# A change to a kernel

A Trainium2 kernel in raw Bass. Each change is traced through the code before it is run; then its result is given, and at the end why.

## The inputs

From the reference program:

~~~python
D_MODEL = 2048
BATCH = 1
SEQ = 256
DEPTH = 1
D_MIX = D_MODEL
HEAD_DIM = 128
ATT_HEADS = (D_MIX // 2) // HEAD_DIM
D_ATT = ATT_HEADS * HEAD_DIM
D_RNN = D_MIX - D_ATT
RNN_BLOCKS = 8
RNN_BLOCK = D_RNN // RNN_BLOCKS
CONV_WIDTH = 4
LRU_C = 8.0
Q_BLOCK = 128
COL_Q = 0
COL_K = COL_Q + D_ATT
COL_V = COL_K + D_ATT
COL_F = COL_V + D_ATT
COL_RX = COL_F + ATT_HEADS
COL_RG = COL_RX + D_RNN
D_IN_PROJ = COL_RG + D_RNN
N_GROUPS = 4
EXPERTS_PER_GROUP = 8
N_EXPERTS = N_GROUPS * EXPERTS_PER_GROUP
TOP_K_INNER = 2
D_EXPERT = D_MODEL // 8
D_PLE = 256
FORGET_BIAS_INIT = 2.0
EPS = 1e-6
N_HEADS_DIFF = 6
N_HEADS_MOBA = 4
N_HEADS_DIL = 6
N_SELF_HEADS = N_HEADS_DIFF + N_HEADS_MOBA + N_HEADS_DIL
W_DIFF = N_HEADS_DIFF * HEAD_DIM
W_MOBA = N_HEADS_MOBA * HEAD_DIM
W_DIL = N_HEADS_DIL * HEAD_DIM
MIX_WIDTH = W_DIFF + W_MOBA + W_DIL
DIFF_QK_DIM = HEAD_DIM // 2
MOBA_BLOCK = 256
MOBA_TOPK = 3
MOBA_Q_CHUNK = 64
DIL_PAIRS = ((128, 1), (512, 4), (2048, 16))
N_MEM = 256
def setup_inputs(seed=0):
    out = dict(first_inputs(seed))
    for name, value in second_inputs(seed + 1).items():
        if name != "x":
            out[name + "_2"] = value
    return out
def setup_inputs(seed=0):
    import zlib
    import numpy as np
    out = dict(_drawn_inputs(seed))
    spreads = {}
    factors = {'mix_norm': 3.053,
     'q_norm': 5.334,
     'k_norm': 5.74,
     'b_rec_gate': 8.0,
     'b_in_gate': 8.0,
     'ple_norm': 8.0,
     'g_mix_2': 3.879,
     'diff_lambda_2': 5.557,
     'diff_subln_2': 6.719,
     'g_cross_2': 8.0,
     'g_mem_2': 8.0,
     'g_ffn_2': 4.649,
     'conv_b_2': 31.081,
     'g_final_2': 7.756}
    for name, (base, spread) in spreads.items():
        noise = np.random.default_rng([zlib.crc32(name.encode()), seed]).standard_normal(out[name].shape)
        drawn = base * np.exp(spread * noise) if base else spread * noise
        out[name] = __import__('jax').numpy.asarray(drawn.astype(out[name].dtype))
    for name, factor in factors.items():
        out[name] = (out[name] * factor).astype(out[name].dtype)
    return out
~~~

## The kernel

This version passes the check below. Parts that the changes do not touch are left out, as marked.

~~~python
import math
from contextlib import ExitStack
import numpy as np
import concourse.bass as bass
from concourse import mybir
F32 = mybir.dt.float32
F32R = mybir.dt.float32r
BF16 = mybir.dt.bfloat16
I32 = mybir.dt.int32
ALU = mybir.AluOpType
ACT = mybir.ActivationFunctionType
AX_X = mybir.AxisListType.X
P = 128
S = 256
# ... lines 15 to 17 left out
HEADS1 = 8
# ... lines 19 to 88 left out
    def at(self, k=0, div=1, mul=1):
        v = (self.n + k) // div * mul
        if self.i is None:
            return v
        assert self.per % div == 0
        turn = self.per // div * mul
        return self.i * turn + (v - self.start * turn)
def program(nc, I, out):
    ctx = ExitStack()
    with ctx:
        def sb(name, shape, dt=F32):
            return ctx.enter_context(nc.sbuf_tensor(name, shape, dt))
        def sem(name):
            return ctx.enter_context(nc.semaphore(name))
# ... lines 103 to 122 left out
        def at(name, kb, shape, dt=F32):
            off = int(kb * 1024)
            assert off + (2 if dt == BF16 else 4) * int(np.prod(shape[1:])) <= size, (name, off, shape, size)
            return nc.alloc_sbuf_tensor_at(name, shape, dt, offset=base + off)
        raw = at("raw", 0, [P, RING, CHUNK])
        wlo = at("wlo", 0, [P, RING, CHUNK], F32R)
        whi = at("whi", 32, [P, RING, CHUNK], F32R)
        mw = at("mw", 0, [P, 2 * RING, CHUNK])
        ring_w = [mw[:, g:g + 4, :] for g in GROUP]
        xhl = at("xhl", 64, [P, 2, KT, S], F32R)
        xh, xl = xhl[:, 0, :, :], xhl[:, 1, :, :]
        xp = at("xp", 64, [P, KT, PACK])
        junk_f = at("junk_f", 66, [P, TT, 1536])
        ring_size = 96 * 1024
        base, size = base + ring_size, size - ring_size
        hs = at("hs", 0, [P, TT, D])
        junk_ra = at("junk_ra", 57, [P, 1536])
        junk_la = at("junk_la", 63, [P, 512])
        junk_lv = at("junk_lv", 47, [P, 512])
        junk_rv = at("junk_rv", 41, [P, 1536])
        diag = at("diag", 91.5, [P, TT, P])
        rowR = at("rowR", 90.125, [P, S])
        qk1 = at("qk1", 0, [P, 16, S])
        sq1 = at("sq1", 16, [P, 16, S])
        v1 = at("v1", 16, [P, TT, 1024])
        rxp = at("rxp", 32, [P, RNN_T, 4 + S])
        a_t = at("a_t", 32, [P, RNN_T, S])
        rxc = at("rxc", 41, [P, RNN_T, S])
        gel = at("gel", 49, [P, RNN_T, S])
        r_t = at("r_t", 57, [P, RNN_T, S])
        i_t = at("i_t", 65, [P, RNN_T, S])
        w_rec = at("w_rec", 73, [P, RNN_T, P])
        w_ing = at("w_ing", 77, [P, RNN_T, P])
# ... lines 156 to 161 stand in the diff
        turn = at("turn", 49, [P, 2, 4, P], F32R)
        inv = at("inv", 53, [P, 512])
        inv_l = at("inv_l", 53, [P, 512], F32R)
        inv_h = at("inv_h", 55, [P, 512], F32R)
        o1 = at("o1", 0, [P, 2, HEADS1, S], F32R)
        rnn_h = at("rnn_h", 32, [P, RNN_T, S], F32R)
        rnn_l = at("rnn_l", 49, [P, RNN_T, S], F32R)
        den = at("den", 76, [P, 2, 512])
        z_f = at("z_f", 69, [8, S])
        z_n = at("z_n", 70, [8, S])
        z_y = at("z_y", 71, [8, S])
        z_z = at("z_z", 72, [8, S])
        z_q = at("z_q", 57, [8, S])
        z_s = at("z_s", 58, [8, S])
        z_1 = at("z_1", 59, [8, S])
        t1 = [at("sneg1", 57, [P, 2, 512]), at("e1", 61, [P, 2, 512]), at("pt1", 65, [P, 2, 512])]
        rt_raw = at("rt_raw", 73, [P, KT * N_ROUTER + 92])
        rt_hi = at("rt_hi", 76, [P, KT * N_ROUTER + 92], F32R)
        rt_lo = at("rt_lo", 79, [P, KT * N_ROUTER + 92], F32R)
        lgT = at("lgT", 16, [P, S])
        lg = at("lg", 17, [P, TT, N_ROUTER])
        comb = at("comb", 18, [P, TT, N_EXPERTS])
        oh1 = at("oh1", 18.5, [P, TT, N_EXPERTS])
        oh2 = at("oh2", 19, [P, TT, N_EXPERTS])
        em = at("em", 19.5, [P, TT, N_EXPERTS])
        key = at("key", 20, [P, TT, N_EXPERTS])
        desc = at("desc", 20.5, [P, TT, N_EXPERTS])
        desc4 = at("desc4", 21, [P, TT, N_GROUPS])
        g_sh = at("g_sh", 21.25, [P, TT, N_GROUPS])
# ... lines 191 to 262 left out
        zero = at("zero", 44, [P, S])
        junk_c = at("junk_c", 48, [P, TT, D])
        FA = FF_T - 2
        ah = at("ah", 0, [P, FA, S], F32R)
        al = at("al", FA, [P, FA, S], F32R)
        gpad = at("gpad", 2 * FA, [P, 2, 2 + S])
        cv = at("cv", 2 * FA + 2.0625, [P, 2, S])
        af = at("af", 2 * FA + 4.0625, [P, 2, S])
        gfin = at("gfin", 2 * FA, [P, D])
        acc = [ctx.enter_context(nc.psum_tensor(f"acc{b}", [P, 1024], F32)) for b in range(2)]
        tp = [ctx.enter_context(nc.psum_tensor(f"tp{b}", [P, 512], F32)) for b in range(2)]
        ps = [ctx.enter_context(nc.psum_tensor(f"ps{b}", [P, 512], F32)) for b in range(2)]
        wide_banks = dict(score=[acc[b][:, k * 512:(k + 1) * 512] for b in range(2) for k in range(2)], probs=tp, outs=ps)
        beside_blocks = dict(score=ps, probs=tp[0:1], outs=tp[1:2])
        frev_d = nc.dram_tensor("frev_d", (N_SELF, 384), F32, kind="Internal").ap()
        skew_d = nc.dram_tensor("skew_d", (N_SELF, P, 384), F32, kind="Internal").ap()
        raw_in = [sem(f"raw_in{r}") for r in range(RING)]
        hi_ready, lo_ready = sem("hi_ready"), sem("lo_ready")
        chunk_used = sem("chunk_used")
        acc_free = [sem(f"acc_free{b}") for b in range(2)]
        act_step, dve_step = sem("act_step"), sem("dve_step")
        x_in = [sem(f"x_in{i}") for i in range(4)]
        vec_in, ident_in = sem("vec_in"), sem("ident_in")
        small_in, lam_in, gates_in, late_in = sem("small_in"), sem("lam_in"), sem("gates_in"), sem("late_in")
        consts = sem("consts")
        n_ss0, n_ss1, n_rms = sem("n_ss0"), sem("n_ss1"), sem("n_rms")
        n_inv, n_diag, n_early = sem("n_inv"), sem("n_diag"), sem("n_early")
        fin_scaled = sem("fin_scaled")
        y_half, w_last = sem("y_half"), sem("w_last")
# ... lines 292 to 297 stand in the diff
        la_ready, a_ready, lru_q, lru_root, gel_ready = (sem(n) for n in
                                                         ("la_ready", "a_ready", "lru_q", "lru_root", "gel_ready"))
        sq_ready, ms_mm, ms_root, qk_ready = sem("sq_ready"), sem("ms_mm"), sem("ms_root"), sem("qk_ready")
        inv_ready, inv_hi, inv_lo, inv_mm = (sem(n) for n in ("inv_ready", "inv_hi", "inv_lo", "inv_mm"))
        rnn_ready, rnn_hi, rnn_lo = sem("rnn_ready"), sem("rnn_hi"), sem("rnn_lo")
        s_mm, s_max, s_exp, p_ready = sem("s_mm"), sem("s_max"), sem("s_exp"), sem("p_ready")
        pt_mm, pt_copy, o_mm, o_hi, o_lo = sem("pt_mm"), sem("pt_copy"), sem("o_mm"), sem("o_hi"), sem("o_lo")
        o_sq = sem("o_sq")
        rt_in, rt_split, rt_mm, rt_copy, rt_tp, rt_read, rt_e = (sem(n) for n in
                                                                 ("rt_in", "rt_split", "rt_mm", "rt_copy", "rt_tp", "rt_read", "rt_e"))
        silu_ready, hid_ready, hid_lo = sem("silu_ready"), sem("hid_ready"), sem("hid_lo")
        moe_in, xh_ready, xl_ready, packed_ready = (sem(n) for n in ("moe_in", "xh_ready", "xl_ready", "packed_ready"))
        taken_ready, rank_mm, slots_ready = sem("taken_ready"), sem("rank_mm"), sem("slots_ready")
        t_done = sem("t_done")
        x_copied = sem("x_copied")
        t_read = [sem(f"t_read{b}") for b in range(3)]
        last_done, last_added = sem("last_done"), sem("last_added")
        w_in_g = [sem(f"w_in_g{r}") for r in range(len(GROUP) + 2)]
        w_used = sem("w_used")
        w_ready, y_hi, y_ready = sem("w_ready"), sem("y_hi"), sem("y_ready")
        ov_list, ov_in, ov_pe, ov_act, ov_dve = (sem(n) for n in ("ov_list", "ov_in", "ov_pe", "ov_act", "ov_dve"))
        p_in, pT_ready, gate_ready = sem("p_in"), sem("pT_ready"), sem("gate_ready")
        half_done = sem("half_done")
        b_mm, b_f, b_out, b_rows, b_in = (sem(n) for n in ("b_mm", "b_f", "b_out", "b_rows", "b_in"))
        mem_in, km_ready, vm_ready, qc_ready = sem("mem_in"), sem("km_ready"), sem("vm_ready"), sem("qc_ready")
        cv_ready, sil2, af_ready, a_hi, a_lo = (sem(n) for n in ("cv_ready", "sil2", "af_ready", "a_hi", "a_lo"))
        rt_pad = sem("rt_pad")
        ple_prod, conv2 = sem("ple_prod"), sem("conv2")
        gf_in, fin_ready, out_done = sem("gf_in"), sem("fin_ready"), sem("out_done")
# ... lines 327 to 494 left out
        def _(pool):
# ... lines 496 to 508 left out
            pool.dma_start(f_raw[:, 0:KT * 8], I["w_f"]).then_inc(late_in, 16)
            pool.dma_start(negsel[:, :, :], I["negsel"]).then_inc(late_in, 16)
            pool.dma_start(causal[:, :], I["causal"]).then_inc(late_in, 16)
# ... lines 512 to 516 left out
            pool.wait_ge(o_lo, HEADS1)
# ... lines 518 to 530 left out
            pool.wait_ge(o_mm, HEADS1 + 1)
# ... lines 532 to 539 left out
        M1 = HEADS1
        M2 = sum(comps2)
        def operands2(u, c):
            q, k = tiles2(u)
            if u < N_DIFF:
                part = slice(64 * c, 64 * c + 64)
                return qk2[part, q, :], qk2[part, k, :]
# ... lines 547 to 554 left out
        AT = [dict(units=HEADS1, comps=[1] * HEADS1, causal=True, m0=0, u0=0, t=t1, held=2, **beside_blocks),
              dict(units=N_SELF, comps=comps2, causal=True, m0=M1, u0=HEADS1, t=t2, held=2, **beside_blocks),
              dict(units=N_MEM_HEADS, comps=[1] * N_MEM_HEADS, causal=False, m0=M1 + M2, u0=HEADS1 + N_SELF, t=t3, held=4,
# ... lines 558 to 585 left out
        def _(pe):
# ... lines 587 to 589 left out
            def three(o, wh, wl, ah_, al_, first, last, weights_stationary):
# ... lines 591 to 593 left out
                for j, (w, a) in enumerate(pairs):
                    lhsT, rhs = (w, a) if weights_stationary else (a, w)
                    mm = pe.matmul(o, lhsT, rhs, start=first and j == 0, stop=last and j == 2, skip_group_check=True)
# ... lines 597 to 608 left out
            def both_terms(out, wh, wl, ahl, k, first, last, tiles):
                for ct in range(tiles):
                    pe.matmul(out(ct).rearrange("p (m n) -> p m n", m=2), wh[:, ct * P:ct * P + P], ahl[:, :, k, :], start=first,
                              stop=False, skip_group_check=True)
                for ct in range(tiles):
                    mm = pe.matmul(out(ct)[:, S:2 * S], wl[:, ct * P:ct * P + P], ahl[:, 0, k, :], start=False, stop=last,
                                   skip_group_check=True)
# ... lines 616 to 684 left out
            def spread_rows():
                pe.wait_ge(n_diag, spreads.n + 1)
                for t in range(TT):
                    mm = pe.matmul(ps[1][:, t * P:t * P + P], mean[:, :], diag[:, t, :], start=True, stop=True,
                                   skip_group_check=True)
                mm.then_inc(n_spread, 1)
                spreads.n += 1
            def run_in(count):
                for _ in range(count):
                    pe.matmul(ps[0][:, 0:P], mean[:, :], mean[:, :], start=True, stop=True, skip_group_check=True)
# ... lines 695 to 724 left out
            def scored(a, s, operands, scores_extra=None):
                A = AT[a]
                for c in range(A["comps"][s]):
# ... lines 728 to 733 left out
                    for t, (c0, c1, _) in enumerate(spans(A)):
                        w = c1 - c0
                        mm = pe.matmul(o[:, c0:c1], q[:, t * P:t * P + P], k[:, 0:w], start=True,
                                       stop=scores_extra is None, skip_group_check=True)
# ... lines 738 to 750 left out
            def valued(a, u, v):
# ... lines 752 to 758 left out
                if A["causal"]:
                    pe.matmul(o[:, 0:S], v(0), pt[:, 0:S], start=True, stop=False, skip_group_check=True)
                    mm = pe.matmul(o[:, P:S], v(1), pt[:, S:S + P], start=False, stop=True, skip_group_check=True)
                else:
                    pe.matmul(o[:, 0:S], v(0), pt[:, 0:S], start=True, stop=False, skip_group_check=True)
                    mm = pe.matmul(o[:, 0:S], v(1), pt[:, S:2 * S], start=False, stop=True, skip_group_check=True)
# ... lines 765 to 789 left out
            for t in range(RNN_T):
                if t >= 2:
                    pe.wait_ge(gate_read, t - 1)
                pe.matmul(ps[t % 2][:, 0:S], w_rec[:, t, :], rxc[:, t, :], start=True, stop=True, skip_group_check=True)
                pe.matmul(ps[t % 2][:, S:2 * S], w_ing[:, t, :], rxc[:, t, :], start=True, stop=True,
                          skip_group_check=True).then_inc(gate_mm, 1)
# ... lines 796 to 804 left out
                           k == 0, k == KT - 1, True)
            mm.then_inc(f_done, 1)
            pe.wait_ge(gate_read, RNN_T)
            def qk_means(b):
                pe.wait_ge(sq_ready, 2 * b + 2)
                for j in range(4):
                    g = 4 * b + j
                    mm = pe.matmul(ps[0][32 * j:32 * j + 32, :], pick[:, 31 - b:63 - b],
                                   sq1[:, 2 * g:2 * g + 2, :].rearrange("p a b -> p (a b)"), start=b == 0, stop=b == 1,
                                   skip_group_check=True)
                if b == 1:
                    mm.then_inc(ms_mm, 1)
            def qk_spread(i):
                if i == 0:
                    pe.wait_ge(inv_lo, 1)
                if i >= 2:
                    pe.wait_ge(qk_ready, i - 1)
                g = QK_ORDER[i]
                pe.matmul(ps[i % 2][:, :], turn[:, g // 4, g % 4, :], inv_h[:, :], start=True, stop=False, skip_group_check=True)
                pe.matmul(ps[i % 2][:, :], turn[:, g // 4, g % 4, :], inv_l[:, :], start=False, stop=True,
                          skip_group_check=True).then_inc(inv_mm, 1)
            def means(c):
                if c in (1, 3):
                    qk_means(c // 2)
            def spreads_on(c):
                if c == 0:
                    qk_spread(0)
                if c < 7:
                    qk_spread(c + 1)
            tokens(current, before=means)
# ... lines 835 to 842 stand in the diff
                    c = rg.n % 4
                    if c == 0:
                        rg_out.append(take())
                    feature_chunk(rg_out[-1], xhl, c)
                    rg.n += 1
            pe.wait_ge(qk_ready, 8)
            attend(0, lambda u, c: (qk1[:, u, :], qk1[:, HEADS1 + u, :]),
                   lambda u: lambda kt: v1[:, kt, u * P:u * P + P], minus_c, rg_blocks)
            def mix1(k):
                if k < HEADS1:
                    return o1[:, 0, k, :], o1[:, 1, k, :]
                return rnn_h[:, k - HEADS1, :], rnn_l[:, k - HEADS1, :]
            def mix1_ready(c):
                if c < HEADS1 // 2:
                    pe.wait_ge(o_lo, 2 * c + 2)
                else:
                    pe.wait_ge(rnn_lo, 1 if c < KT // 2 - 1 else 2)
            added1 = added_before(0)
            def beside_mix(c):
                if c < MADE1:
                    added1(c)
                    norm_step(h, norms.n, c)
            tokens(mix1, before=mix1_ready)
            tokens(mix1)
            tokens(mix1)
            tokens(mix1, before=beside_mix)
            before = leading(h, added1, rows=False, made=MADE1, begin=3)
            pe.wait_ge(rt_split, 1)
            for k in range(KT):
# ... lines 872 to 886 left out
            pe.matmul(ps[0][:, 0:32], tri_b[:, :], taken[:, 0, :], start=True, stop=True, skip_group_check=True)
            pe.matmul(ps[0][:, 32:64], ones_b[:, :], taken[:, 0, :], start=True, stop=False, skip_group_check=True)
            pe.matmul(ps[0][:, 32:64], tri_b[:, :], taken[:, 1, :], start=False, stop=True, skip_group_check=True)
            pe.matmul(ps[0][:, 64:96], ones_b[:, :], taken[:, 0, :], start=True, stop=False, skip_group_check=True)
            pe.matmul(ps[0][:, 64:96], ones_b[:, :], taken[:, 1, :], start=False, stop=True,
                      skip_group_check=True).then_inc(rank_mm, 1)
# ... lines 893 to 901 left out
            def gather(kt):
# ... lines 903 to 905 left out
                for m in range(2 * TT):
                    mm = pe.matmul(o[:, :], x_k[m // TT][:, m % TT, kt, :], g_pack[:, m % TT, :], start=m == 0,
                                   stop=m == 2 * TT - 1, skip_group_check=True)
                mm.then_inc(t_done, 1)
            def scatter(g, k):
# ... lines 911 to 914 left out
                pe.matmul(o[:, :], GT[:, g % 2, q], yh[:, cs], start=True, stop=False, skip_group_check=True)
                pe.matmul(o[:, :], GT[:, g % 2, q], yl[:, cs], start=False, stop=True, skip_group_check=True).then_inc(t_done, 1)
            def transpose(g):
# ... lines 918 to 922 left out
                for t in range(TT):
                    mm = pe.matmul(o[:, S + t * P:S + (t + 1) * P], G[:, t, pair_cols(g)], ident_b[:, :], start=True,
                                   stop=True, skip_group_check=True)
                mm.then_inc(t_done, 1)
            def weights():
                o = use()
                for g in range(PAIRS):
                    for m in range(3 * TT):
                        mm = pe.matmul(o[:, 2 * g:2 * g + 2], G[:, m % TT, pair_cols(g)], c3[:, m // TT, m % TT, 2 * g:2 * g + 2],
                                       start=m == 0, stop=m == 3 * TT - 1, skip_group_check=True)
                mm.then_inc(t_done, 1)
            def gate_up(g, i):
# ... lines 935 to 946 left out
                for k in range(8):
                    for e in range(2):
                        r = slice(64 * e, 64 * e + 64)
                        x_e = xg_turn[g % 2][:, c % 2 * 8 + k, r] if g else xg_first[c % 2][:, k, r]
                        mm = pe.matmul((up_out(g) if c // 2 else ps[0][:, 0:256])[r, :], x_e,
                                       w[:, 2 * e + k // 4, k % 4 * 256:(k % 4 + 1) * 256], start=c % 2 == 0 and k == 0,
                                       stop=c % 2 == 1 and k == 7, skip_group_check=True)
                mm.then_inc(w_used, 1)
            def last_scatter(k):
# ... lines 956 to 962 left out
                pe.matmul(last_sum[k], GT[:, (PAIRS - 1) % 2, q], yh[:, cs], start=True, stop=False, skip_group_check=True)
                pe.matmul(last_sum[k], GT[:, (PAIRS - 1) % 2, q], yl[:, cs], start=False, stop=True,
                          skip_group_check=True).then_inc(last_done, 1)
            def overflow():
                pe.wait_ge(ov_list, 1)
                count = pe.value_load(over_i[0:1, 0:1], min_val=0, max_val=MAX_OVER)
                with pe.If(count > 0):
# ... lines 970 to 978 left out
                    with pe.Fori(0, count) as i:
                        for m in range(4):
                            o = ((ps[0], ps[1]), (acc[1][:, 0:512], acc[1][:, 512:1024]))[m // 2]
                            pe.wait_ge(ov_in, i * OV_IN + (16 * m + 16))
                            for q in range(PACK // P):
                                c = q % 2 * 256 + m % 2 * P
                                for k in range(KT):
                                    mm = pe.matmul(o[q // 2][:, c:c + P], xp[:, k, q * P:(q + 1) * P], ov_w[:, k, :],
                                                   start=k == 0, stop=k == KT - 1, skip_group_check=True)
                            mm.then_inc(ov_pe, 1)
                        pe.wait_ge(ov_dve, i * OV_DVE + 1)
                        for m in range(2):
                            for q in range(PACK // P):
                                mm = pe.matmul(tp[0][:, m * S:(m + 1) * S], ov_hid[:, q, m * P:(m + 1) * P], ov_gt[:, q, :],
                                               start=q == 0, stop=q == PACK // P - 1, skip_group_check=True)
# ... lines 994 to 997 left out
                        for k in range(8):
# ... lines 999 to 1002 left out
                            for m in range(2):
                                mm = pe.matmul(acc[0][:, k % 2 * 512:k % 2 * 512 + 512],
                                               hid_o[:, m * S + k % 2 * P:m * S + k % 2 * P + P],
                                               w2[:, m * 1024 + k // 2 % 2 * 512:m * 1024 + k // 2 % 2 * 512 + 512], start=m == 0, stop=m == 1,
                                               skip_group_check=True)
                            mm.then_inc(ov_pe, 1)
                        pe.wait_ge(ov_dve, i * OV_DVE + OV_DVE)
            def down(g, j):
# ... lines 1011 to 1017 left out
                for c in range(2):
                    if step == N_STEPS - 1 and c == 1:
                        pe.wait_ge(w_last, 32)
                    for b in range(2):
                        for e in range(2):
                            r = slice(64 * e, 64 * e + 64)
                            n5 = slice(b * 512, b * 512 + 512)
                            mm = pe.matmul(acc[c][r, n5], hid_t[:, j, r], w[:, 2 * e + c, n5], start=j == 0, stop=j == 1,
                                           skip_group_check=True)
# ... lines 1027 to 1082 left out
            def mixed_chunk(c):
# ... lines 1084 to 1087 left out
                else:
                    pe.wait_ge(o_lo, HEADS1 + 2 * c + 2)
# ... lines 1090 to 1114 left out
            def beside_heads(s, half):
                g = s - NORM2
                if half == 0 and 0 <= g < N_DIFF // 2:
# ... lines 1118 to 1120 left out
                    pe.matmul(ps[(m + 1) % 2][:, :], mean[:, :], qk2[:, N_DIFF + 2 * g:N_DIFF + 2 * g + 2, :].rearrange("p a b -> p (a b)"),
                              start=True, stop=True, skip_group_check=True).then_inc(ms_mm, 1)
# ... lines 1123 to 1164 left out
            tokens(heads3, 2, lambda c: pe.wait_ge(o_lo, HEADS1 + N_SELF + 2 * c + 2))
# ... lines 1166 to 1187 left out
        def _(act):
# ... lines 1189 to 1193 left out
            def split(k):
# ... lines 1195 to 1200 left out
                act.activation(whi[:, m % RING, :], raw[:, m % RING, :], ACT.Copy).then_inc(hi_ready, 1)
# ... lines 1202 to 1205 left out
            def own(ins):
                ins.then_inc(act_step, 1)
                steps.n += 1
# ... lines 1209 to 1226 left out
            def norm_part(hi, g):
                k = norms.n
                act.wait_ge(n_tp, 8 * k + g + 1)
                for j in range(2):
                    kt = 2 * g + j
                    o = act.activation(hi[:, kt, :], tp[g % 2][:, j * S:(j + 1) * S], ACT.Copy,
# ... lines 1233 to 1261 left out
            def copied(a, u):
# ... lines 1263 to 1268 left out
                act.activation(pt[:, u % A["held"], 0:w], bank(A, "probs", u)[:, 0:w], ACT.Copy).then_inc(pt_copy, 1)
# ... lines 1270 to 1275 left out
                        outputs(s - 3)
                    beside(s, 0)
                    if 1 <= s <= N:
                        copied(a, s - 1)
                    beside(s, 1)
                outputs(N - 1)
            act.wait_ge(consts, 1)
            act.activation(warm[:, :], eps[:, :], ACT.Copy)
            act.wait_ge(vec_in, 16)
            def first_splits(g):
                if g == 1:
                    split(0)
                    split(1)
                elif g in (3, 5):
                    split(g // 2 + 1)
                elif g == 7:
                    consume(1)
            norm_parts(xh, first_splits)
            consume(3)
            for i in range(4):
                act.wait_ge(x_in[i], 32)
            norm_rows(h, hs[:, 0, :])
            consume(4)
            consume(8)
            bl.n += 4
            act.wait_ge(lam_y, 1)
            act.activation(lru_t[:, 1, :], lru_t[:, 0, :], ACT.Exp, scale=-1.0).then_inc(lam_e, 1)
            act.wait_ge(lam_dot, 2)
            act.activation(lam[:, 2:4], lam[:, 0:2], ACT.Exp).then_inc(lam_e, 1)
            act.wait_ge(late_in, 48)
# ... lines 1306 to 1311 stand in the diff
                act.activation(r_t[:, t, :], ps[t % 2][:, 0:S], ACT.Sigmoid, bias=col(V_BREC + t))
                act.activation(i_t[:, t, :], ps[t % 2][:, S:2 * S], ACT.Sigmoid, bias=col(V_BIN + t)).then_inc(gate_read, 1)
            def decay(b):
                two_t = slice(2 * b, 2 * b + 2)
                act.wait_ge(la_ready, b + 1)
                act.activation(a_t[:, two_t, :], r_t[:, two_t, :], ACT.Exp, scale=-1.0)
                act.activation(r_t[:, two_t, :], r_t[:, two_t, :], ACT.Tanh).then_inc(a_ready, 1)
            def root(b):
                two_t = slice(2 * b, 2 * b + 2)
                act.wait_ge(lru_q, b + 1)
                act.activation(r_t[:, two_t, :], r_t[:, two_t, :], ACT.Sqrt).then_inc(lru_root, 1)
            def squares(b):
                for c in range(2):
                    act.wait_ge(acc_free[bl.n % 2], bl.n // 2 + 1)
                    bl.n += 1
                act.activation(sq1[:, 4 * b:4 * b + 4, :], qk1[:, 4 * b:4 * b + 4, :], ACT.Square).then_inc(sq_ready, 1)
            act.wait_ge(b_out, 16)
            consume(4)
            squares(0)
            decay(0)
            consume(4)
            root(0)
            decay(1)
            consume(4)
            squares(1)
            root(1)
            consume(4)
            decay(2)
            consume(4)
            squares(2)
            root(2)
            decay(3)
            consume(4)
            root(3)
            squares(3)
            consume(4)
            act.wait_ge(f_abs, 1)
            act.activation(z_y[:, :], z_n[:, :], ACT.Exp, scale=-1.0).then_inc(f_y, 1)
            act.wait_ge(ms_mm, 1)
            act.activation(inv[:, :], ps[0][:, :], ACT.Sqrt, bias=eps[:, 0:1]).then_inc(ms_root, 1)
            consume(2)
            act.wait_ge(inv_ready, 1)
            act.activation(inv_h[:, :], inv[:, :], ACT.Copy).then_inc(inv_hi, 1)
            consume(10)
            bl.n += 2
            def out1(u):
                act.wait_ge(o_mm, u + 1)
                act.activation(o1[:, 0, u, :], bank(AT[0], "outs", u)[:, 0:S], ACT.Copy).then_inc(o_hi, 1)
            def gelu(tiles, blocks):
                for _ in range(blocks):
                    act.wait_ge(acc_free[bl.n % 2], bl.n // 2 + 1)
                    bl.n += 1
                act.activation(gel[:, tiles, :], gel[:, tiles, :], ACT.Gelu_apprx_tanh).then_inc(gel_ready, 1)
            def rg_blocks(s, half):
                consume(FILL1[s] - 1 if half else 1)
                if half and s == HEADS1:
                    gelu(slice(0, 6), 3)
            attend(0, out1, rg_blocks)
            act.wait_ge(rnn_ready, 1)
            act.activation(rnn_h[:, 0:6, :], gel[:, 0:6, :], ACT.Copy).then_inc(rnn_hi, 1)
            gelu(slice(6, 8), 1)
            act.wait_ge(rnn_ready, 2)
            act.activation(rnn_h[:, 6:8, :], gel[:, 6:8, :], ACT.Copy).then_inc(rnn_hi, 1)
            consume(8)
            act.wait_ge(rt_in, 16)
            act.wait_ge(rt_pad, 1)
            act.activation(rt_hi[:, :], rt_raw[:, :], ACT.Copy).then_inc(rt_e, 1)
            consume(8)
            act.wait_ge(p_in, 16)
            act.activation(pT_h[:, :, :], pT[:, :, :], ACT.Copy).then_inc(rt_e, 1)
# ... lines 1382 to 1395 left out
            act.activation(lgT[:, :], ps[0][:, 0:S], ACT.Copy).then_inc(rt_copy, 1)
            def embedded(b):
                act.wait_ge(chunk_used, n.n + 1)
                act.activation(upb[:, :, b * 512:(b + 1) * 512], acc[bl.n % 2][:, :].rearrange("p (t n) -> p t n", t=TT),
                               ACT.Copy).then_inc(acc_free[bl.n % 2], 1)
# ... lines 1401 to 1403 left out
            for half in range(2):
                ks = slice(8 * half, 8 * half + 8)
                for t in range(TT):
                    act.activation(x_hi[:, t, ks, :], h[:, t, :].rearrange("p (q k) -> p k q", k=KT)[:, ks, :], ACT.Copy,
# ... lines 1408 to 1416 left out
            def gathered(kt):
                act.wait_ge(t_done, tu.n + 1)
                b = tu.n % 3
                act.activation(xp[:, kt, :], slots_tp[b][:, :], ACT.Copy, scale=gain_q[:, kt:kt + 1]).then_inc(t_read[b], 1)
                tu.n += 1
            def evict(g):
                act.wait_ge(w_ready, 1)
                act.wait_ge(w_used, STEPS * (g + 1))
                for b in range(2):
                    act.activation(yh[:, b * 1024:(b + 1) * 1024], acc[b][:, :], ACT.Copy,
                                   scale=w_slot[:, g:g + 1]).then_inc(y_hi, 1)
            def transposed(g):
                b = tu.n % 3
                act.wait_ge(t_done, tu.n + 1)
                act.activation(hid_t[:, :, :].rearrange("p a b -> p (a b)"), slots_tp[b][:, 0:S], ACT.Copy).then_inc(hid_lo, 1)
                act.activation(GT[:, g % 2, :], slots_tp[b][:, S:2 * S], ACT.Copy).then_inc(t_read[b], 1)
# ... lines 1433 to 1435 left out
            def copies(dst, first, ks):
                for e in range(2):
                    act.activation(dst[:, :, e * SLOTS:(e + 1) * SLOTS], xp[:, ks, bass.ds(first[e], SLOTS)],
                                   ACT.Copy).then_inc(x_copied, 1)
# ... lines 1440 to 1450 left out
            def overflow():
                act.wait_ge(ov_list, 1)
                count = act.value_load(over_i[0:1, 0:1], min_val=0, max_val=MAX_OVER)
                with act.If(count > 0):
                    after_uses(act, BEFORE_LAST)
                    for k in range(2):
                        act.wait_ge(ov_pe, 1)
                        act.activation(ov_gt[:, 2 * k:2 * k + 2, :].rearrange("p a b -> p (a b)"), tp[k][:, :], ACT.Copy,
# ... lines 1459 to 1485 left out
            def evict_last():
                for k in range(4):
# ... lines 1488 to 1491 left out
                    act.activation(yh[:, k * 512:(k + 1) * 512], acc[k // 2][:, k % 2 * 512:k % 2 * 512 + 512], ACT.Copy,
# ... lines 1493 to 1526 left out
            def out2(u):
                q, k = tiles2(u)
                act.wait_ge(o_mm, HEADS1 + u + 1)
                if u < N_DIFF:
                    act.wait_ge(o_lo, HEADS1 + u + 1)
                    act.activation(qk2[:, k, :], qk2[:, q, :], ACT.Square).then_inc(o_sq, 1)
                else:
                    act.activation(qkr[:, k, :], bank(AT[1], "outs", u)[:, 0:S], ACT.Copy).then_inc(o_hi, 1)
            def beside_heads(s, half):
# ... lines 1536 to 1541 left out
                if half == 0 and 1 <= g <= N_DIFF // 2:
                    act.wait_ge(qk_ready, 8 + g)
                    act.activation(qkr[:, N_DIFF + 2 * g - 2:N_DIFF + 2 * g, :], qk2[:, 2 * g - 2:2 * g, :], ACT.Copy).then_inc(rnn_hi, 1)
# ... lines 1545 to 1558 left out
            def out3(u):
                act.wait_ge(o_mm, HEADS1 + N_SELF + u + 1)
                act.activation(hh_[:, u, :], bank(AT[2], "outs", u)[:, 0:S], ACT.Copy).then_inc(o_hi, 1)
# ... lines 1562 to 1576 left out
            def hidden2(dst, first=False):
# ... lines 1578 to 1590 left out
                act.activation(dst, af[:, :, :], ACT.Copy).then_inc(a_hi, 1)
# ... lines 1592 to 1619 left out
            act.activation(h[:, 1, 0:1536], h[:, 1, 0:1536], ACT.Copy,
                           scale=rstd2[:, (rows.n - 1) % 2, 1:2]).then_inc(fin_scaled, 1)
        @block.vector
        def _(dve):
# ... lines 1624 to 1628 left out
            def split(k):
# ... lines 1630 to 1633 left out
                dve.tensor_tensor(wlo[:, m % RING, :], raw[:, m % RING, :], whi[:, m % RING, :],
                                  ALU.subtract).then_inc(lo_ready, 1)
# ... lines 1636 to 1639 left out
            def own(ins):
                ins.then_inc(dve_step, 1)
                steps.n += 1
            def mine():
                dve.wait_ge(dve_step, steps.at())
# ... lines 1645 to 1695 left out
            def norm_part(hi, lo, g):
                k = norms.n
                dve.wait_ge(n_hi, 8 * k + g + 1)
                for j in range(2):
                    kt = 2 * g + j
                    o = dve.scalar_tensor_tensor(lo[:, kt, :], tp[g % 2][:, j * S:(j + 1) * S],
                                                 col(V_GAIN + k * KT + kt), hi[:, kt, :], ALU.mult, ALU.subtract)
# ... lines 1703 to 1761 left out
                    if s < N and comps[s] == 2:
                        finish(A, s, first[s], e, sneg)
                    if 1 <= s <= N and comps[s - 1] == 1:
                        finish(A, s - 1, first[s - 1], e, sneg)
                    if not late and s >= 2:
                        outputs(s - 2)
                    fill(s)
                if late:
                    outputs(N - 1)
            def finish(A, u, f, e, sneg):
                two_c = A["comps"][u] == 2
                m = A["m0"] + f
                dve.wait_ge(s_exp, m + (2 if two_c else 1))
                for c in range(2 if two_c else 1):
                    own(dve.reciprocal(rsum[:, (m + c) % 2, :], stat[:, (m + c) % 2, 2:4]))
                mine()
                if two_c:
                    own(dve.tensor_scalar(rsum[:, (m + 1) % 2, :], rsum[:, (m + 1) % 2, :], lam[:, 5:6], None, ALU.mult))
                for t, (c0, c1, _) in enumerate(spans(A)):
                    d = e[:, u % A["held"], c0:c1]
                    o = dve.tensor_scalar(d, d, rsum[:, m % 2, t:t + 1], None, ALU.mult)
                    if two_c:
                        own(o)
                if two_c:
                    mine()
                    for t, (c0, c1, _) in enumerate(spans(A)):
                        d = e[:, u % A["held"], c0:c1]
                        o = dve.scalar_tensor_tensor(d, sneg[:, (m + 1) % 2, c0:c1], rsum[:, (m + 1) % 2, t:t + 1], d,
                                                     ALU.mult, ALU.add)
# ... lines 1791 to 1797 stand in the diff
            own(dve.memset(pick[:, 31:32], 1.0 / P))
            dve.memset(f_raw[:, KT * 8:], 0.0).then_inc(consts, 1)
            dve.wait_ge(vec_in, 16)
            def first_splits(g):
                if g == 1:
                    split(0)
                    split(1)
                elif g in (3, 5):
                    split(g // 2 + 1)
                elif g == 7:
                    consume(1)
            norm_parts(xh, xl, first_splits)
            consume(3)
            for i in range(4):
                dve.wait_ge(x_in[i], 32)
            dve.wait_ge(ident_in, 16)
            norm_rows(h, hs[:, 1, :])
            consume(4)
            take_rows()
            dve.wait_ge(lam_in, 16)
            for j in range(2):
                dve.tensor_tensor_reduce(lamj[:, j, :], lamv[:, 2 * j, :], lamv[:, 2 * j + 1, :], 1.0, 0.0, ALU.mult, ALU.add,
                                         lam[:, j:j + 1]).then_inc(lam_dot, 1)
            own(dve.tensor_scalar(lru_t[:, 0, :], col(V_LAM, RNN_T), -1.0, None, ALU.mult))
            mine()
            dve.tensor_tensor(lru_t[:, 0, :], lru_t[:, 0, :], col(V_LAM, RNN_T), ALU.max).then_inc(lam_y, 1)
            def conv(b):
                four = range(4 * b, 4 * b + 4)
                for c in range(2):
                    dve.wait_ge(acc_free[c], bl.n // 2)
# ... lines 1828 to 1859 left out
            own(dve.tensor_tensor(lam[:, 4:5], lam[:, 2:3], lam[:, 3:4], ALU.subtract))
# ... lines 1861 to 1865 left out
            dve.tensor_tensor(f_lo[:, :], f_raw[:, :], f_hi[:, :], ALU.subtract).then_inc(f_split, 1)
# ... lines 1867 to 1901 left out
            one_less(1)
            from_rows(qk1[:, 8:10, :])
            consume(2)
            log_a(2)
            consume(2)
            scan(1)
            one_less(2)
            from_rows(qk1[:, 10:12, :])
            consume(2)
            log_a(3)
            consume(2)
            scan(2)
            from_rows(qk1[:, 12:14, :])
            consume(4)
            one_less(3)
            from_rows(qk1[:, 14:16, :])
            scan(3)
            def values(b):
                dve.wait_ge(chunk_used, n.n)
                dve.tensor_tensor(v1[:, :, b * 512:(b + 1) * 512], acc[bl.n % 2][:, :].rearrange("p (t n) -> p t n", t=TT),
                                  by_token(0, 512), ALU.mult).then_inc(acc_free[bl.n % 2], 1)
                bl.n += 1
            consume(4)
            dve.wait_ge(f_done, 1)
            own(dve.tensor_tensor(z_f[:, :], tp[0][0:8, 0:S], rowR[0:8, :], ALU.mult))
            mine()
            own(dve.tensor_scalar(z_f[:, :], z_f[:, :], vec[0:8, V_BF:V_BF + 1], None, ALU.add))
            mine()
            own(dve.tensor_scalar(z_n[:, :], z_f[:, :], -1.0, None, ALU.mult))
            mine()
# ... lines 1932 to 1941 stand in the diff
            dve.wait_ge(inv_hi, 1)
            dve.tensor_tensor(inv_l[:, :], inv[:, :], inv_h[:, :], ALU.subtract).then_inc(inv_lo, 1)
            consume(3)
            for i, g in enumerate(QK_ORDER):
                if i >= 2:
                    consume(1)
                dve.wait_ge(inv_mm, i + 1)
                two_h = qk1[:, 2 * g:2 * g + 2, :].rearrange("p a b -> p (a b)")
                dve.scalar_tensor_tensor(two_h, two_h, qg[:, 0:1] if g < 4 else col(V_KN), ps[i % 2][:, :],
                                         ALU.mult, ALU.mult).then_inc(qk_ready, 1)
                if i == 1:
                    values(0)
            consume(2)
            values(1)
            def out1(u):
                dve.wait_ge(o_hi, u + 1)
                dve.tensor_tensor(o1[:, 1, u, :], bank(AT[0], "outs", u)[:, 0:S], o1[:, 0, u, :], ALU.subtract).then_inc(o_lo, 1)
            def gated(tiles, part):
                dve.wait_ge(gel_ready, part)
                mine()
                dve.tensor_tensor(gel[:, tiles, :], gel[:, tiles, :], rxc[:, tiles, :], ALU.mult).then_inc(rnn_ready, 1)
            def low(tiles, part):
                dve.wait_ge(rnn_hi, part)
                dve.tensor_tensor(rnn_l[:, tiles, :], gel[:, tiles, :], rnn_h[:, tiles, :], ALU.subtract).then_inc(rnn_lo, 1)
            rg = Count()
            def rg_blocks(s):
                if s in (3, 5, 7):
                    late = n.n % 4
                    n.n -= late
                    from_rows(gel[:, 2 * rg.n:2 * rg.n + 2, :])
# ... lines 1972 to 1974 left out
            dve.wait_ge(late_in, 48)
# ... lines 1976 to 1981 left out
            for b in range(4):
# ... lines 1983 to 1990 left out
                if b == 1:
                    dve.wait_ge(rt_e, 1)
                    dve.tensor_tensor(rt_lo[:, :], rt_raw[:, :], rt_hi[:, :], ALU.subtract).then_inc(rt_split, 1)
                if b == 2:
                    dve.wait_ge(rt_e, 2)
                    dve.tensor_tensor(pT_l[:, :, :], pT[:, :, :], pT_h[:, :, :], ALU.subtract).then_inc(pT_ready, 1)
# ... lines 1997 to 2032 left out
            dve.tensor_tensor(g_sh[:, :, :], gl, per(0, [P, TT, N_GROUPS]), ALU.subtract).then_inc(rt_read, 1)
# ... lines 2034 to 2047 left out
            dve.tensor_tensor(r_s[:, 6, :], r_s[:, 4, :], r_s[:, 2, :], ALU.subtract).then_inc(rt_read, 1)
# ... lines 2049 to 2051 left out
            def low_rows(half):
                ks = slice(8 * half, 8 * half + 8)
                for t in range(TT):
                    dve.wait_ge(xh_ready, TT * half + t + 1)
                    dve.scalar_tensor_tensor(x_lo[:, t, ks, :], h[:, t, :].rearrange("p (q k) -> p k q", k=KT)[:, ks, :],
                                             rstd2[:, 1, t:t + 1], x_hi[:, t, ks, :], ALU.mult, ALU.subtract).then_inc(xl_ready, 1)
# ... lines 2058 to 2066 left out
            own(dve.tensor_tensor(start_e[:, :], until_e[:, :], count_e[:, :], ALU.subtract))
# ... lines 2068 to 2086 left out
            own(dve.tensor_tensor(place[:, :, :], place[:, :, :], window[:, :].unsqueeze(1).to_broadcast(each), ALU.subtract))
# ... lines 2088 to 2111 left out
            own(dve.tensor_tensor(c_rest[:, :, :], comb[:, :, :], c3[:, 0, :, :], ALU.subtract))
# ... lines 2113 to 2115 left out
            own(dve.tensor_tensor(c3[:, 2, :, :], c_rest[:, :, :], c3[:, 1, :, :], ALU.subtract))
# ... lines 2117 to 2161 left out
            def evict(g):
                for b in range(2):
                    dve.wait_ge(y_hi, 2 * g + b + 1)
                    cs = slice(b * 1024, (b + 1) * 1024)
                    dve.scalar_tensor_tensor(yl[:, cs], acc[b][:, :], w_slot[:, g:g + 1], yh[:, cs], ALU.mult,
                                             ALU.subtract).then_inc(y_ready, 1)
# ... lines 2168 to 2210 left out
            def evict_last(first):
                for k in range(first, first + 2):
                    dve.wait_ge(y_hi, 2 * (PAIRS - 1) + k + 1)
                    cs = slice(k * 512, (k + 1) * 512)
                    dve.scalar_tensor_tensor(yl[:, cs], acc[k // 2][:, k % 2 * 512:k % 2 * 512 + 512], w_slot[:, PAIRS - 1:PAIRS],
                                             yh[:, cs], ALU.mult, ALU.subtract).then_inc(y_ready, 1)
# ... lines 2217 to 2287 left out
            def out2(u):
                q, k = tiles2(u)
                o = bank(AT[1], "outs", u)[:, 0:S]
                if u < N_DIFF:
                    dve.wait_ge(o_mm, HEADS1 + u + 1)
                    dve.tensor_copy(qk2[:, q, :], o).then_inc(o_lo, 1)
                else:
                    dve.wait_ge(o_hi, HEADS1 + u - N_DIFF + 1)
                    dve.tensor_tensor(qkr[:, q, :], o, qkr[:, k, :], ALU.subtract).then_inc(o_lo, 1)
# ... lines 2297 to 2303 left out
            def normed_low(g):
                dve.wait_ge(rnn_hi, 2 + g + 1)
                dve.tensor_tensor(qkr[:, 2 * g:2 * g + 2, :], qk2[:, 2 * g:2 * g + 2, :], qkr[:, N_DIFF + 2 * g:N_DIFF + 2 * g + 2, :],
                                  ALU.subtract).then_inc(rnn_lo, 1)
# ... lines 2308 to 2356 left out
            def out3(u):
                dve.wait_ge(o_hi, HEADS1 + N_SELF - N_DIFF + u + 1)
                dve.tensor_tensor(hl_[:, u, :], bank(AT[2], "outs", u)[:, 0:S], hh_[:, u, :], ALU.subtract).then_inc(o_lo, 1)
# ... lines 2360 to 2372 left out
            def hidden2(t0, hi, lo, first=False):
# ... lines 2374 to 2411 left out
                dve.tensor_tensor(lo, af[:, :, :], hi, ALU.subtract).then_inc(a_lo, 1)
# ... lines 2413 to 2459 left out
def _constants():
# ... lines 2461 to 2465 left out
    neg = np.zeros((P, HEADS1, P), np.float32)
    for u in range(HEADS1):
        neg[u, u, :] = -1.0
    c["negsel"] = neg
# ... lines 2470 to 2490 left out
def kernel(**inputs):
# ... lines 2492 to 2500 left out
    forget[:HEADS1, 0] = a["b_forget"][0]
# ... lines 2502 to 2507 left out
    arrays["w_f"] = rows(a["w_in"][0][:, COL_F:COL_F + HEADS1])
# ... lines 2509 to 2519 left out
~~~

## The check

Each version is built for the chip and then run in the instruction-level simulator with its race detector on. The run must end, and the outputs must be finite and agree with the reference within bounds. A version can fail by a data race, a semaphore race, a deadlock, NaN or inf, wrong values, a read of memory that it has not written, or a refusal by the build. The simulator fills memory that was never written with NaN and refuses most reads of bytes that still belong to an earlier tile.

## Change 1, to the kernel above

~~~diff
--- before.py
+++ after.py
@@ -156,6 +156,8 @@
         negsel = at("negsel", 81, [P, HEADS1, P])
         causal = at("causal", 85, [P, S])
         c_cum = at("c_cum", 86, [P, S])
+        negsel_r = at("negsel_r", 81, [P, HEADS1, P], F32R)
+        c_hl = at("c_hl", 91.5, [P, S], F32R)
         f_raw = at("f_raw", 87, [P, KT * 8 + 120])
         f_hi = at("f_hi", 88, [P, KT * 8 + 120], F32R)
         f_lo = at("f_lo", 89, [P, KT * 8 + 120], F32R)
@@ -292,6 +294,7 @@
         n_tp, n_hi, n_lo = sem("n_tp"), sem("n_hi"), sem("n_lo")
         n_spread = sem("n_spread")
         lam_y, lam_dot, lam_e = sem("lam_y"), sem("lam_dot"), sem("lam_e")
+        neg_ready = sem("neg_ready")
         f_split, f_done, f_z, f_y, f_abs, c_ready = (sem(n) for n in
                                                      ("f_split", "f_done", "f_z", "f_y", "f_abs", "c_ready"))
         conv_done, gate_mm, gate_read = sem("conv_done"), sem("gate_mm"), sem("gate_read")
@@ -835,8 +838,9 @@
             tokens(current, before=spreads_on)
             pe.wait_ge(c_ready, 1)
             pe.wait_ge(late_in, 48)
+            pe.wait_ge(neg_ready, 1)
             def minus_c(u, o, w):
-                return pe.matmul(o, negsel[:, u, :], c_cum[:, 0:w], start=False, stop=True, skip_group_check=True)
+                return pe.matmul(o, negsel_r[0:64, u, :], c_hl[0:64, 0:w], start=False, stop=True, skip_group_check=True)
             rg_out, rg = [], Count()
             def rg_blocks(s, half):
                 for _ in range(FILL1[s] - 1 if half else 1):
@@ -1306,6 +1310,7 @@
             act.activation(f_hi[:, :], f_raw[:, :], ACT.Copy).then_inc(f_z, 1)
             row_of = ident[:, :].rearrange("p (j r) -> p r j", j=4)[:, 0:2, :].unsqueeze(3).to_broadcast([P, 2, 4, P])
             act.activation(turn[:, :, :, :], row_of, ACT.Copy)
+            act.activation(negsel_r[32:40, :, :], negsel[0:8, :, :], ACT.Copy).then_inc(neg_ready, 1)
             consume(8)
             for t in range(RNN_T):
                 act.wait_ge(gate_mm, t + 1)
@@ -1791,7 +1796,6 @@
                 o.then_inc(p_ready, 1)
             own(dve.memset(eps[:, :], EPS))
             own(dve.memset(mean[:, :], 1.0 / P))
-            own(dve.memset(c_cum[:, :], 0.0))
             own(dve.memset(rxp[:, :, 0:4], 0.0))
             own(dve.memset(pick[:, :], 0.0))
             mine()
@@ -1932,10 +1936,15 @@
             dve.tensor_tensor(z_n[:, :], z_n[:, :], z_f[:, :], ALU.max).then_inc(f_abs, 1)
             dve.wait_ge(f_y, 1)
             own(dve.memset(z_1[:, :], 1.0))
+            own(dve.memset(c_hl[:, :].bitcast(F32), 0.0))
             log1p(z_y[:, :], z_z[:, :], z_q[:, :], z_s[:, :], z_n[:, :])
             own(dve.scalar_tensor_tensor(z_f[:, :], z_f[:, :], 0.0, z_n[:, :], ALU.min, ALU.subtract))
             mine()
-            dve.tensor_tensor_scan(c_cum[0:8, :], z_1[:, :], z_f[:, :], 0.0, ALU.mult, ALU.add).then_inc(c_ready, 1)
+            own(dve.tensor_tensor_scan(c_cum[0:8, :], z_1[:, :], z_f[:, :], 0.0, ALU.mult, ALU.add))
+            mine()
+            own(dve.tensor_copy(c_hl[0:8, :], c_cum[0:8, :]))
+            mine()
+            dve.tensor_tensor(c_hl[32:40, :], c_cum[0:8, :], c_hl[0:8, :], ALU.subtract).then_inc(c_ready, 1)
             dve.wait_ge(ms_root, 1)
             dve.reciprocal(inv[:, :], inv[:, :]).then_inc(inv_ready, 1)
             consume(1)
~~~

### Trace

**Step 1. Hunks in order.**
- Tensors: `negsel_r` [P,8,128] F32R at 81 KiB (over `negsel`) and `c_hl` [P,256] F32R at 91.5 KiB are added.
- A semaphore `neg_ready` is added.
- PE waits `neg_ready >= 1`. `minus_c` now multiplies `negsel_r[0:64, u, :]` by `c_hl[0:64, 0:w]`; it was full-height F32.
- ACT copies `negsel[0:8]` to `negsel_r[32:40]` and increments `neg_ready`.
- DVE loses the early `memset(c_cum, 0.0)`.
- DVE gains `memset(c_hl)`. The scan becomes `own`, followed by a copy into `c_hl[0:8]` and a subtract into `c_hl[32:40]`, which now carries `c_ready`.

**Step 2. Address map.** `negsel_r` is 8·128·4 = 4096 bytes, 81 to 85 KiB, exactly `negsel`; `causal` starts at 85. `c_hl` is 1024 bytes, 91.5 to 92.5 KiB. `diag` at 91.5 is [P,2,128] F32, also 1024 bytes, so the two coincide and no space is added. `rowR` ends at 91.125. `f_lo` is 248·4 = 992 bytes from 89, ending before 90. `c_cum` is 86 to 87. Among the printed buffers of this phase only `diag` overlaps `c_hl`.

**Step 3. Does the memset of `c_hl` destroy a `diag` still in use?** In the first norm, PE reads `diag` in `spread_rows` and the last matmul does `mm.then_inc(n_spread, 1)`. DVE calls `take_rows()` after that norm. Its body is left out, but it is the step that makes `rowR`, which `z_f = tp[0]*rowR` reads before the new memset. `f_done` also gives an order independent of that body: PE increments it on a matmul in the block before the gates, and DVE waits `dve.wait_ge(f_done, 1)` before the memset. PE matmuls complete in program order, as the Trainium skill states for TensorE, and the norm's spread comes earlier in the PE stream than the matmul that carries `f_done`. The first use of `diag` is therefore over.

**Step 4. Does the second norm write `diag` while heads still read `c_hl`?** The last reader is the `minus_c` of head 7. The value matmul of head 7 follows it on PE and yields `o_mm` 8; ACT's `out1(7)` waits `o_mm >= 8` and DVE's `out1(7)` waits `o_hi >= 8`. The second norm needs `h` after the mix product, which waits `o_lo` up to 8. The next `diag` comes from statistics of that `h` or a later one, so it lies behind the last read.

**Step 5. Who writes every byte the matmul reads?** Rows 0..63 of both operands count.
- `c_hl`: the memset covers all 128 rows, the copy rows 0..7, the subtract rows 32..39. The rest stays 0.
- `negsel_r`: the pool DMA fills `negsel[:, :, :]` from an array of P rows made by `np.zeros`, with -1 at `neg[u, u, :]`. ACT overwrites rows 32..39.

Rows 8..31 and 40..63 are 0 on both sides, so no NaN enters. Those bytes were written under the name `negsel`, at the same addresses.

**Step 6. Order of the ACT copy.** ACT has `act.wait_ge(late_in, 48)` three instructions earlier; three DMAs of 16 give 48, the full count of `f_raw`, `negsel` and `causal`. So the DMA's zeros in rows 32..39 land before ACT writes there. Source rows 0..7 and destination rows 32..39 are disjoint, and 32 is a quadrant start. PE waits both `late_in` 48 and `neg_ready` 1. Only one increment of `neg_ready` is printed. The neighbour copy into `turn` sits at 49 to 53 KiB, apart from this one.

**Step 7. DVE chain.** `memset(z_1)` and `memset(c_hl)` are both `own`. The `mine()` before the scan waits for the whole `dve_step` count, covering both. The scan is `own`, then `mine()`; the copy reads finished `c_cum[0:8]`, then `mine()`; the subtract reads a finished `c_hl[0:8]`. The subtract carries `c_ready`, so PE's single wait stands after memset, copy and subtract. The subtract's two SBUF inputs both start at partition 0, so the mixed-quadrant hang named by the Trainium skill does not arise; its output at partition 32 may only make it be held.

**Step 8. Removed memset of `c_cum`.** It zeroed rows 8..127 for the old full-height matmul. The printed readers now are the copy and the subtract, both on `[0:8]`, which the scan writes in full. The `mine()` after the `pick` memset waits on a running count, so one fewer `own` leaves it balanced.

**Step 9. Could the extra waits deadlock?** ACT's copy depends only on `late_in`, which ACT already needed. PE waits `neg_ready` long after that point; ACT reaches it before the `consume(8)` that follows. The DVE additions wait only on DVE itself. No cycle forms.

**Step 10. Values.** For head u, row u contributes -hi[u] and row 32+u contributes -lo[u]; both weight entries are -1, which any rounding keeps. hi is c rounded to F32R and lo is the remainder rounded again, the same split that `rt_hi`/`rt_lo` use. The sum is -c to nearly full fp32 precision, and the selector broadcasts it over 128 query rows as before.

**Step 11. Legality of the matmul.** K = 64 from partition 0 on both operands, M = 128, N = 128 or 256 within one bank. Accumulation follows a `start=True` score matmul of 128 rows into the same columns. Does a change of row height break the sum? The 64-row tile starts at row 0 and shares row groups with the full-height matmul, so the two are not disjoint row tiles running side by side, and the PSUM flags go by bank and quadrant. Output stays fp32, and F32R beside F32 changes only how operands are read.

**Step 12. Can F32R operands have F32 writers?** Rows 0..31 of `negsel_r` arrive by DMA under an F32 name, and the memset goes through `.bitcast(F32)`. The values 0 and -1 are exact. A builder rule that every F32R operand be rounded by its producer would bear on this; the Trainium skill does not say, and no printed line shows one. This stays a residual risk of a refusal.

**Step 13. Weighing.** No fault follows from the printed lines. The riskiest new access is the memset of `c_hl` over `diag`, closed by `dve.wait_ge(f_done, 1)` on the early side and by `dve.wait_ge(o_hi, u + 1)` on the late side. Next comes the F32R operand written through F32. The forecast is a pass, with a build refusal as the likeliest alternative.

Verdict before the run: it passes the check (chance of passing: 73 in 100).

### Result

The version read memory that it had not written, or went out of bounds.

~~~text
RuntimeError: Attempt to read data for sbuf tensor negsel_r_77 (id: 52) accessed memory that's potentially conflicting with
  - negsel_74 (line 126, 
~~~

## Trying a fix

The message refuses a read through `negsel_r_77` of bytes that still belong to `negsel_74`; it is cut after `(line 126, `. The pool DMA fills all rows under `negsel`. The added ACT copy writes only rows 32..39 under `negsel_r`, but the changed `minus_c` reads `negsel_r[0:64, u, :]`, so rows 0..31 and 40..63 were never written under that name. Step 5 takes equal addresses as enough. A repair must write every row that the matmul reads through `negsel_r`. A single in-place copy does so, as `split` does from `raw` to `wlo`; the second selector block then comes from `_constants`, so no copy reads `negsel` after its rows change owner. `c_hl` needs no such mending: its memset, copy and subtract all go through `c_hl`.

~~~diff
--- before.py
+++ after.py
@@ -1311,5 +1311,5 @@
             row_of = ident[:, :].rearrange("p (j r) -> p r j", j=4)[:, 0:2, :].unsqueeze(3).to_broadcast([P, 2, 4, P])
             act.activation(turn[:, :, :, :], row_of, ACT.Copy)
-            act.activation(negsel_r[32:40, :, :], negsel[0:8, :, :], ACT.Copy).then_inc(neg_ready, 1)
+            act.activation(negsel_r[:, :, :], negsel[:, :, :], ACT.Copy).then_inc(neg_ready, 1)
             consume(8)
             for t in range(RNN_T):
@@ -2476,4 +2476,5 @@
     for u in range(HEADS1):
         neg[u, u, :] = -1.0
+        neg[32 + u, u, :] = -1.0
     c["negsel"] = neg
     dist = 255 - np.arange(384)
~~~

The copy writes all 128 rows under `negsel_r` after `late_in` reaches 48, and PE still waits for its one `neg_ready` increment. Rows u and 32+u both hold -1, so the sum stays -hi-lo. No address, semaphore count or space total changes. The copy is in place, element for element at equal width. What remains is a hidden second fault: the bitcast memset of `c_hl` over `diag`, or values near a bound. A pass is likely. Chance of passing: 85 in 100.

The patched version passed the check.

The run confirms that the read through `negsel_r` is accepted and that the values stay within bounds; the patched version was not run on a chip. Each row that `minus_c` reads is now written under `negsel_r`, which removes the refusal. Rows 0..63 hold the same values as in the failing version, so the patch only satisfies the check and removes no fault that a chip would meet. The comparison with `split` is loose: there a DVE subtract, not a copy, writes `wlo` over `raw`. No order is added. ACT no longer builds the second selector block, which `_constants` now supplies, and rows 64..127 are copied though unread. Neither hunk was tested alone.

## Why change 1 failed

The check's statement gives the rule: most reads of bytes that still belong to an earlier tile are refused. Before the change `minus_c` read `negsel` itself, the name under which the pool DMA had written every row. On the chip the failing version's result follows from code and is not run: PE waits `late_in` 48 and `neg_ready` 1, and the bytes hold -1 and 0 as intended. Only the checker objects.

The trace in hindsight. Step 5 went wrong. It wrote "Those bytes were written under the name `negsel`, at the same addresses" and closed on that, assuming that correct, finite bytes were enough. The 64 rows read and the 8 rows written as `negsel_r` were both in the printed lines.

Step 2 had found that the two buffers coincide, yet steps 3, 4 and 6 treated the overlaps as a matter of the order of uses, not of ownership. For `c_hl` over `diag` the full memset settles ownership as well. Step 12 came back to the F32 writers but asked only about rounding and a build refusal. Step 13 then wrote that no fault follows from the printed lines and ranked the `c_hl` memset as the riskiest access. It put the F32R operand written through F32 second, but not as a read of another tensor's bytes.

The order argument in step 6 and the value argument in step 10 agree with the code; they bear on the result, not on ownership. Step 3 misplaces `f_done`: PE increments it after the gate matmuls, just before `pe.wait_ge(gate_read, RNN_T)`, not in a block before the gates; its conclusion about `diag` is not weakened by that.

To carry over. When a change allocates a second tensor over a buffer's bytes, compare the rows and columns read under the new name with those written under it; most reads of rows left over from the old name are refused by this simulator even when their values are right. A view of the same tensor is no such second name: the memset through `c_hl[:, :].bitcast(F32)` counts as a write of `c_hl`, and the patched version passed with it.
